# A change to a kernel

A Trainium2 kernel in raw Bass. Each change is traced through the code before it is run; then its result is given, and at the end why.

## The inputs

From the reference program:

~~~python
D_MODEL = 1024
BATCH = 1
SEQ = 512
DEPTH = 2
MIX_WIDTH = D_MODEL
CONV_WIDTH = MIX_WIDTH // 2
CONV_GROUPS = 8
CONV_K = 3
RET_HEADS = 4
RET_WIDTH = MIX_WIDTH - CONV_WIDTH
RET_HEAD_DIM = RET_WIDTH // RET_HEADS
CHUNK = 128
D_FF = 4 * D_MODEL
ROPE_BASE = 10000.0
EPS = 1e-6
N_MOD = 6
IN_SIZES = (CONV_WIDTH, CONV_WIDTH, CONV_WIDTH, RET_WIDTH, RET_WIDTH, RET_WIDTH, RET_WIDTH)
IN_COLS = sum(IN_SIZES)
IN_SPLITS = [int(s) for s in np.cumsum(IN_SIZES)[:-1]]
kernel_name = "hybrid_shortconv_retention_adaln_trunk"
_drawn_inputs = setup_inputs
def setup_inputs(seed: int = 0) -> dict:
    key = jax.random.key(seed)
    ks = jax.random.split(key, 14)
    f32 = jnp.float32
    x = jax.random.normal(ks[0], (BATCH, SEQ, D_MODEL), f32)
    c = jax.random.normal(ks[1], (BATCH, D_MODEL), f32)
    norm1_g = 1.0 + 0.05 * jax.random.normal(ks[2], (DEPTH, D_MODEL), f32)
    w_in = jax.random.normal(ks[3], (DEPTH, D_MODEL, IN_COLS), f32) * D_MODEL ** -0.5
    conv_w = jax.random.normal(ks[4], (DEPTH, CONV_K, CONV_WIDTH), f32) * CONV_K ** -0.5
    ret_norm_g = 1.0 + 0.05 * jax.random.normal(ks[5], (DEPTH, RET_WIDTH), f32)
    w_out = jax.random.normal(ks[6], (DEPTH, MIX_WIDTH, D_MODEL), f32) * MIX_WIDTH ** -0.5
    norm2_g = 1.0 + 0.05 * jax.random.normal(ks[7], (DEPTH, D_MODEL), f32)
    w_up = jax.random.normal(ks[8], (DEPTH, D_MODEL, D_FF), f32) * D_MODEL ** -0.5
    w_down = jax.random.normal(ks[9], (DEPTH, D_FF, D_MODEL), f32) * D_FF ** -0.5
    w_ada = jax.random.normal(ks[10], (DEPTH, D_MODEL, N_MOD * D_MODEL), f32) * (0.5 * D_MODEL ** -0.5)
    b_ada = 0.02 * jax.random.normal(ks[11], (DEPTH, N_MOD * D_MODEL), f32)
    final_g = 1.0 + 0.05 * jax.random.normal(ks[12], (D_MODEL,), f32)
    return {"x": x, "c": c, "norm1_g": norm1_g, "w_in": w_in, "conv_w": conv_w,
            "ret_norm_g": ret_norm_g, "w_out": w_out, "norm2_g": norm2_g,
            "w_up": w_up, "w_down": w_down, "w_ada": w_ada, "b_ada": b_ada,
            "final_g": final_g}
def setup_inputs(seed=0):
    import zlib
    import numpy as np
    out = dict(_drawn_inputs(seed))
    spreads = {}
    factors = {'ret_norm_g': 5.365}
    for name, (base, spread) in spreads.items():
        noise = np.random.default_rng([zlib.crc32(name.encode()), seed]).standard_normal(out[name].shape)
        drawn = base * np.exp(spread * noise) if base else spread * noise
        out[name] = __import__('jax').numpy.asarray(drawn.astype(out[name].dtype))
    for name, factor in factors.items():
        out[name] = (out[name] * factor).astype(out[name].dtype)
    return out
~~~

## The kernel

This version passes the check below. Parts that the changes do not touch are left out, as marked.

~~~python
from contextlib import ExitStack
import concourse.bass as bass
from concourse import mybir
P = 128
D = 1024
T = 512
DEPTH = 2
KT = D // P
HEADS = 4
EPS = 1e-6
SLOTS = 4
UNITS = 100
STEPS = UNITS // SLOTS
MODS = 6 * KT
TOKEN_TILES = T // P
HALVES = (slice(0, T // 2), slice(T // 2, T))
WHOLE = slice(0, T)
HALVES_D = (slice(0, D // 2), slice(D // 2, D))
# ... lines 19 to 21 left out
CHUNK = 4
# ... lines 23 to 35 left out
C_G1, C_G2, C_CONV, C_RET = 0, 8, 16, 28
PARAMS = 32
# ... lines 38 to 43 left out
def trunk(nc, xT, c_cols, weights, ada, params, bias, final_g, identity, tables, outT):
    with ExitStack() as ctx:
        def sb(name, shape, dt=F32):
            return ctx.enter_context(nc.sbuf_tensor(name, shape, dt))
        def sem(name):
            return ctx.enter_context(nc.semaphore(name))
        arena_at = -(-nc.sbuf_base // 32) * 32
        arena = sb("arena", [P, 16, D])
# ... lines 52 to 91 left out
        x = sb("x", [P, KT, T])
        h_hi = sb("h_hi", [P, KT, T], F32R)
        h_lo = sb("h_lo", [P, KT, T], F32R)
        w_raw = sb("w_raw", [P, SLOTS, D])
        w_hi = sb("w_hi", [P, SLOTS, D], F32R)
        w_lo = sb("w_lo", [P, SLOTS, D], F32R)
        ada_at = -(-nc.sbuf_base // 32) * 32
        ada_raw = sb("ada_raw", [P, SLOTS, D])
        s_hi = nc.alloc_sbuf_tensor_at("s_hi", [P, 4, T], F32R, offset=ada_at + 2 * D * 4)
        tab_at = -(-nc.sbuf_base // 32) * 32
        tab = sb("tab", [P, tables.shape[1]])
# ... lines 103 to 107 left out
        ident = sb("ident", [P, P])
        c_col = sb("c_col", [P, 2, KT])
        c_act = sb("c_act", [P, D])
        par = sb("par", [P, DEPTH * PARAMS])
        bia = sb("bia", [P, DEPTH * MODS])
        fin_g = sb("fin_g", [P, KT])
        mod = sb("mod", [P, MODS])
        ada_sum = sb("ada_sum", [P, 2])
# ... lines 116 to 121 stand in the diff
        eps = sb("eps", [P, 1])
        vsum = sb("vsum", [P, HEADS])
        ones = sb("ones", [P, P])
        mean_d = sb("mean_d", [P, 1])
        mean_e = sb("mean_e", [P, P], F32R)
        buf_a = sb("buf_a", [P, 2, T])
        buf_b = sb("buf_b", [P, 2, T])
        ring = [buf_a[:, 0, :], buf_a[:, 1, :], buf_b[:, 0, :], buf_b[:, 1, :]]
        ssum = sb("ssum", [P, T])
        std = sb("std", [P, TOKEN_TILES])
        rstd = sb("rstd", [P, TOKEN_TILES])
        z = sb("z", [P, T + 2])
        ps = ctx.enter_context(nc.psum_tensor("ps", [P, 8, T], F32))
# ... lines 135 to 137 left out
        STAT, RMS, O = 4, 5, 7
        OUT_BANK = ((6, 7, 0, 1), (2, 3, 6, 7))
        QK_BANK = (4, 5, 2, 3)
        LAST_BANK = ((0, 1, 2, 3, 6, 7, 0, 1), (2, 3, 6, 7, 2, 3, 6, 7))
        S1, S2, S3, S4 = range(4)
        T1, T2, T3, T4 = range(4)
        C11, M7, C12, C21 = range(4)
# ... lines 145 to 153 stand in the diff
        ada_in = [sem(f"ada_in{i}") for i in range(SLOTS)]
        consts = sem("consts")
        c_exp, c_step, c_ps, c_ready = sem("c_exp"), sem("c_step"), sem("c_ps"), sem("c_ready")
        w_hi_done = sem("w_hi_done")
        w_lo_done = sem("w_lo_done")
        pe_half = sem("pe_half")
        pe_unit = sem("pe_unit")
        ada_done = sem("ada_done")
        x_squared, x_added = sem("x_squared"), sem("x_added")
        sh_product, sh_summed, sh_ready = sem("sh_product"), sem("sh_summed"), sem("sh_ready")
        sc_summed = sem("sc_summed")
        mod_added = sem("mod_added")
        evac_act = sem("evac_act")
        evac_dve = sem("evac_dve")
        xs_hi, xs_lo = sem("xs_hi"), sem("xs_lo")
        sq_ready = sem("sq_ready")
        ssum_added = sem("ssum_added")
# ... lines 171 to 176 stand in the diff
        c2_added = sem("c2_added")
        s_raw, s_hi_done, s_split = sem("s_raw"), sem("s_hi_done"), sem("s_split")
        t_raw, t_hi_done, t_split = sem("t_raw"), sem("t_hi_done"), sem("t_split")
        rope_step = sem("rope_step")
        rope_done = sem("rope_done")
        v_ready, v_summed = sem("v_ready"), sem("v_summed")
        v_centered = sem("v_centered")
# ... lines 184 to 199 left out
        def _(sp):
            def load_weight(l, step, j, free=True):
                u = l * UNITS + step * SLOTS + (SLOTS + j)
                if free:
                    sp.wait_ge(w_lo_done, u + 1)
                sp.dma_start(w_raw[:, j, :], weights[bass.ds(below(u, DEPTH * UNITS), 1), :, :].rearrange("a p n -> p (a n)")
                             ).then_inc(w_in[j], 16)
            def load_ada(b, slot, since):
                sp.wait_ge(ada_done, b + (SLOTS - since + 1))
                sp.dma_start(ada_raw[:, slot, :],
                             ada[bass.ds(below(b + FIRST_MODS, DEPTH * MODS), 1), :, :].rearrange("a p n -> p (a n)")
                             ).then_inc(ada_in[slot], 16)
            def load_step(l, step, adas, b, since=SLOTS):
                for j in range(SLOTS):
                    load_weight(l, step, j)
                    for a in range(j * adas // SLOTS, (j + 1) * adas // SLOTS):
                        load_ada(b + a, a % since, since)
# ... lines 217 to 243 stand in the diff
                for j in range(SLOTS):
                    load_weight(l, 0, j, free=l > 0)
                if l < 1:
                    at = slice(HEADS * T, HEADS * T + 2 * T)
                    sp.dma_start(tab[:, at], tables[:, at]).then_inc(rope_in, 16)
                for j in range(SLOTS):
                    load_ada(b0 + j, j, SLOTS)
                at = slice(0, HEADS * T)
                sp.dma_start(tab[:, at], tables[:, at]).then_inc(decay_in, 16)
                load_step(l, 1, 4, b0 + 4)
                load_step(l, 2, 4, b0 + 8)
                with sp.Fori(0, HEADS) as i:
# ... lines 256 to 283 left out
            for half, at in enumerate(HALVES):
                for k in range(0, KT, 2):
                    sp.wait_ge(out_ready, half * KT + k + 2)
# ... lines 287 to 290 left out
        def _(pe):
# ... lines 292 to 297 left out
            def unit(u, j, bank, hi, lo, k0=0, first=True, last=True, high=w_hi, low=w_lo):
                pe.wait_ge(w_lo_done, u + (SLOTS + 1))
                for k in range(KT):
                    mm = three(bank, j, k, hi[:, k0 + k, :], lo[:, k0 + k, :], first and k == 0, last and k == KT - 1,
                               high=high, low=low)
                mm.then_inc(pe_unit, 1)
            def unit_half(j, bank, half, hi, lo, k0=0, first=True, last=True):
                for k in range(KT):
                    mm = three(bank, j, k, hi[:, k0 + k, :], lo[:, k0 + k, :], first and k == 0, last and k == KT - 1,
# ... lines 307 to 311 left out
            def mean_squares(n, half, added, tiles=2):
                pe.wait_ge(ssum_added, added + 2)
                for t in range(half * 2, half * 2 + tiles):
                    mm = nc.tensor.matmul(ps[:, STAT, t:t + 1], ssum[:, t * P:(t + 1) * P], mean_d[:],
                                          start=True, stop=True, skip_group_check=True)
                mm.then_inc(stat_ps, 1)
            def spread(n, half, at):
                pe.wait_ge(norm_r, n * 4 + half * 2)
                nc.tensor.matmul(ps[:, RMS, at], ones[:], ssum[:, at], start=True, stop=True).then_inc(rinv_ps, 1)
            def v_tile(k, t, units, start, last, own=False):
                a, b = units
                out = ps[:, t, a * P:b * P].rearrange("p (a n) -> p a n", n=P)
                hh, hl = h_hi[:, k, t * P:(t + 1) * P], h_lo[:, k, t * P:(t + 1) * P]
                high, low = (v_hi, v_lo) if own and b == 2 else (w_hi, w_lo)
                wh, wl = high[:, a:b, k * P:(k + 1) * P], low[:, a:b, k * P:(k + 1) * P]
                nc.tensor.matmul(out, hh, wh, start=start, stop=False, skip_group_check=True)
                nc.tensor.matmul(out, hh, wl, start=False, stop=False, skip_group_check=True)
                return nc.tensor.matmul(out, hl, wh, start=False, stop=last, skip_group_check=True)
            def v_end(k0, tiles, xs=None):
                for units in ((0, 2), (2, 4)):
                    for k in range(k0, KT):
                        if xs is not None and units[0] == 0:
                            pe.wait_ge(xs_lo, xs + (k + 1))
                        for t in tiles:
                            mm = v_tile(k, t, units, False, k == KT - 1, own=xs is not None)
# ... lines 337 to 339 left out
            def v_step(u, xs, n, added):
                for units in ((0, 2), (2, 4)):
                    for j in range(*units):
                        pe.wait_ge(w_lo_done, u + (j + SLOTS + 1))
                    for part in ([0, 1],) if units[0] == 0 else ([0], [1]):
                        for k in range(KT):
                            if units[0] == 0:
                                pe.wait_ge(xs_lo, xs + (k + 1))
                            for t in part:
                                mm = v_tile(k, t, units, units[0] == 0 and k == 0, k == KT - 1, own=True)
# ... lines 350 to 362 left out
            def first_step(u, xs, n, added):
# ... lines 364 to 387 left out
                for j in range(SLOTS):
                    for k in range(4, KT):
                        if j == 0:
                            pe.wait_ge(xs_lo, xs + (KT + k + 1))
                        mm = product(1, j, k)
                    mm.then_inc(pe_unit, 1)
            def down(u, u_split, evac, group):
                pe.wait_ge(xs_lo, u_split)
                for j in (2, 3):
# ... lines 397 to 399 left out
                    for m in range(2):
                        for k in range(CHUNK):
                            mm = three(2 * j + m, j, CHUNK * m + k, u_hi[:, CHUNK * group + k, :],
                                       u_lo[:, CHUNK * group + k, :], k == 0, k == CHUNK - 1)
                    mm.then_inc(pe_unit, 1)
            def down_half(j, half, evac):
                for m in (2 * j, 2 * j + 1):
                    bank = LAST_BANK[half][m]
# ... lines 408 to 411 left out
                    for k in range(CHUNK):
                        mm = three(bank, j, CHUNK * (m % 2) + k, u_hi[:, CHUNK + k, :], u_lo[:, CHUNK + k, :],
                                   k == 0, k == CHUNK - 1, HALVES[half])
                    if half and m % 2:
                        mm.then_inc(pe_unit, 1)
                    else:
                        mm.then_inc(pe_half, 1)
            def pair(u, l, p, evac):
                def product(bank, w_high, w_low, high, low, first=False):
                    out = ps[:, bank, HALVES[0]]
                    for k in range(4):
# ... lines 423 to 425 left out
                        mm = nc.tensor.matmul(out, wl, high(k), start=False, stop=k == 3, skip_group_check=True)
# ... lines 427 to 431 left out
                def mixed(bank, w_high, w_low, t, first=False):
                    return product(bank, w_high, w_low, lambda k: t_hi[:, t, k, :], lambda k: t_lo[:, t, k, :], first)
                pe.wait_ge(evac_act, evac)
                pe.wait_ge(c2_added, l * (2 * PAIRS) + p * 2 + 4)
                pe.wait_ge(w_lo_done, u + (SLOTS + 1))
# ... lines 437 to 446 left out
                pe.wait_ge(w_lo_done, u + (SLOTS + 2))
                mixed(C21, w_hi[:, 1, T:2 * T], w_lo[:, 1, T:2 * T], T4).then_inc(pair_ps, 1)
                pe.wait_ge(s_split, l * (4 * PAIRS) + p * 4 + 4)
                pe.wait_ge(pair_copied, l * (4 * PAIRS) + p * 4 + 4)
                product(C12, s_hi[:, S4, :], s_lo[:, S4, :], lambda k: h_hi[:, 4 + k, HALVES[1]],
                        lambda k: h_lo[:, 4 + k, HALVES[1]]).then_inc(pe_unit, 2)
            pe.sem_inc(pe_unit, SLOTS)
            pe.sem_inc(o_ps, 1)
            pe.wait_ge(consts, 1)
            for i in range(2):
# ... lines 457 to 473 stand in the diff
                for j in range(2 * SLOTS):
                    if j in (2, 3):
                        pe.wait_ge(v_centered, l * TOKEN_TILES + j)
                    elif j >= SLOTS:
                        pe.wait_ge(evac_act, ea + (EA_QK + j - SLOTS + 1))
                    early = l == 0 and j < 2
                    unit(u0 + (U_QK + j), j % SLOTS, QK_BANK[j % SLOTS], h_hi, h_lo,
                         high=v_hi if early else w_hi, low=v_lo if early else w_lo)
                with pe.Fori(0, HEADS) as h:
                    uh = u0 + h * SLOTS + U_HEAD
                    pe.wait_ge(evac_act, ea + h * 2 + (EA_HEAD - 1))
                    unit(uh, 0, 0, h_hi, h_lo)
# ... lines 486 to 488 left out
                    for jt in range(TOKEN_TILES - 1):
# ... lines 490 to 493 left out
                        for i, (k, q) in enumerate(((k_hi, q_hi), (k_hi, q_lo), (k_lo, q_hi))):
                            mm = nc.tensor.matmul(out, k[:, keys], q[:, queries], start=(i == 0), stop=(i == 2),
                                                  skip_group_check=True)
                        if jt != 2:
                            mm.then_inc(s_ps, 1)
                    nc.tensor.matmul(ps[:, S_BANK[3], S_COL[3]:S_COL[3] + P], k_last[:],
                                     qkT[:, bass.ds(h * 2, 1), 3 * P:T].rearrange("p a t -> p (a t)"),
                                     start=False, stop=True, skip_group_check=True).then_inc(s_ps, 1)
# ... lines 502 to 504 left out
                    for jt in range(TOKEN_TILES):
                        pe.wait_ge(s_ready, l * 16 + h * 4 + (jt + 1))
                        n = T - jt * P
                        mm = nc.tensor.matmul(ps[:, O, jt * P:T], v_cur[:, jt * P:(jt + 1) * P],
                                              s_T[:, S_AT[jt]:S_AT[jt] + n], start=(jt == 0), stop=(jt == 3),
                                              skip_group_check=True)
                    mm.then_inc(o_ps, 1)
# ... lines 512 to 518 left out
                for k0, k1 in ((0, 6), (6, KT)):
                    for j in range(SLOTS):
                        if k0 == 0:
                            pe.wait_ge(w_lo_done, u0 + (U_OUT + j + SLOTS + 1))
                        for k in range(k0, k1):
                            if j == 0:
                                pe.wait_ge(xs_lo, xs + (XS_Y + k + 1))
                            mm = three(j, j, k, y_hi[:, k, :], y_lo[:, k, :], k == 0, k == KT - 1)
# ... lines 527 to 572 left out
        def _(act):
# ... lines 574 to 585 left out
            def norm_root(n, half, tiles=2):
                act.wait_ge(stat_ps, n * 2 + half)
                t = slice(half * 2, half * 2 + 2) if tiles == 2 else slice(0, tiles)
                nc.scalar.activation(std[:, t], ps[:, STAT, t], ACT.Sqrt, bias=eps[:, 0:1]).then_inc(norm_std, 1)
            def high(n, which, half, k):
                shift = 2 * k if which == 0 else M_SH2 + k
                act.wait_ge(xr_ready, n * 16 + (half * KT + k - 7))
                nc.scalar.activation(h_hi[:, k, HALVES[half]], (xr_all[:, k, :] if which else ring[k % 4])[:, HALVES[half]],
                                     ACT.Identity,
                                     bias=mod[:, shift:shift + 1]).then_inc(xs_hi, 1)
            def square(added, s, xk, at=WHOLE):
                act.wait_ge(ssum_added, added + s + 1)
                nc.scalar.activation(buf_a[:, s % 2, at], xk, ACT.Square).then_inc(sq_ready, 1)
            def between(l, step, n, which, squares):
# ... lines 600 to 603 left out
                norm_root(n, 0)
                if which:
                    split_hi(l, step, 0)
                    split_hi(l, step, 1)
# ... lines 608 to 612 left out
                split_hi(l, step, 2)
# ... lines 614 to 616 left out
                split_hi(l, step, 3)
                norm_root(n, 1)
                for k in range(KT):
                    high(n, which, 1, k)
            act.sem_inc(std_ready, 1)
            act.wait_ge(c_in, 32)
            nc.scalar.activation(c_col[:, 1, :], c_col[:, 0, :], ACT.Exp, scale=-1.0).then_inc(c_exp, 1)
# ... lines 624 to 643 stand in the diff
                nc.scalar.activation(mod[:, 2 * k:2 * k + 1], sh_sum[:, k:k + 1], ACT.Identity,
                                     bias=bia[:, 2 * k:2 * k + 1]).then_inc(sh_ready, 1)
# ... lines 646 to 665 stand in the diff
                for j in range(SLOTS):
# ... lines 667 to 673 stand in the diff
                        nc.scalar.copy((w_hi if l else v_hi)[:, j, :], w_raw[:, j, :]).then_inc(w_hi_done, 1)
                    else:
                        split_hi(l, 0, j)
                if l > 0:
                    act.wait_ge(evac_dve, l * ED + 2)
                    for i in range(2):
                        nc.scalar.copy(ps[:, 6 + i, :], c_act[:, HALVES_D[i]]).then_inc(c_ready, 1)
                for i in range(2):
                    for j in range(SLOTS):
                        bank = QK_BANK[j]
                        pe_has(l, i * 4 + (U_QK + j))
                        act.wait_ge(rope_done, l * 8 + i * 4 + (j + 1))
                        nc.scalar.copy(buf_b[0:64, j % 2, :], ps[64:128, bank, :])
                        nc.scalar.copy(buf_b[64:128, j % 2, :], ps[0:64, bank, :])
                        nc.scalar.copy(buf_a[:, j % 2, :], ps[:, bank, :]).then_inc(evac_act, 1)
# ... lines 689 to 691 left out
                with act.Fori(0, HEADS) as h:
                    n = l * HEADS + h
                    pe_has(l, h * 4 + U_HEAD)
                    nc.scalar.activation(egr[:], ps[:, 0, :], ACT.Exp, scale=-1.0)
                    nc.scalar.copy(gr[:], ps[:, 0, :]).then_inc(evac_act, 1)
                    split_hi(l, h + 3, 0)
                    pe_has(l, h * 4 + (U_HEAD + 1))
                    nc.scalar.copy(cc, ps[:, 1, :]).then_inc(evac_act, 1)
# ... lines 700 to 702 left out
                    nc.scalar.activation(buf_a[:, 0, :], ps[:, O, :], ACT.Square).then_inc(osq_ready, 1)
                    act.wait_ge(osq_ready, n + 1)
                    nc.scalar.copy(osq_hi[:], buf_a[:, 0, :]).then_inc(osq_hi_done, 1)
                    split_hi(l, h + 3, 2)
                    act.wait_ge(var_ps, n + 1)
                    nc.scalar.activation(buf_a[:, 1, :], ps[:, STAT, :], ACT.Sqrt, bias=eps[:, 0:1]).then_inc(std_ready, 1)
# ... lines 709 to 711 left out
                    nc.scalar.copy(y_hi[:, bass.ds(h * 2, 1), :].rearrange("p a t -> p (a t)"), conv).then_inc(xs_hi, 1)
                    act.wait_ge(gate_step, n * 3 + 3)
                    nc.scalar.copy(y_hi[:, bass.ds(h * 2 + 1, 1), :].rearrange("p a t -> p (a t)"), buf_b[:, 1, :]
                                   ).then_inc(xs_hi, 1)
# ... lines 716 to 758 left out
                def pair_step(i, q):
                    p, step = i * 4 + q, i * 4 + (10 + q)
# ... lines 761 to 828 left out
        def _(dve):
# ... lines 830 to 835 left out
            def reduce_ada(use, slot, j, pair, by=c_act[:]):
# ... lines 837 to 839 left out
                nc.vector.tensor_tensor_reduce(out=ada_raw[:, slot, :], in0=ada_raw[:, slot, :], in1=by,
                                               scale=1.0, scalar=0.0, op0=ALU.mult, op1=ALU.add,
                                               accum_out=ada_sum[:, j:j + 1]).then_inc(ada_done, 1)
# ... lines 843 to 864 left out
            def norm_scale(n, half, tiles=2):
                t0 = half * 2 if tiles == 2 else 0
# ... lines 867 to 894 left out
            def between(l, step, xs, n, which, rest):
# ... lines 896 to 912 left out
                dve.wait_ge(w_lo_done, l * UNITS + (step * SLOTS + 2 * SLOTS + 2))
# ... lines 914 to 917 left out
            def final(half):
                at = HALVES[half]
                dve.wait_ge(fin_in, 16)
                dve.wait_ge(rinv_ps, 4 * DEPTH + half)
                for k in range(KT):
                    nc.vector.scalar_tensor_tensor(out=x[:, k, at], in0=x[:, k, at], scalar=fin_g[:, k:k + 1],
                                                   in1=rinv[:, at], op0=ALU.mult, op1=ALU.mult).then_inc(out_ready, 1)
            def qk_low(l, h):
                dve.wait_ge(qk_hi_done, l * HEADS + h + 1)
                nc.vector.tensor_tensor(q_lo[:], qkT[:, bass.ds(h * 2, 1), :].rearrange("p a t -> p (a t)"),
                                        q_hi[:].bitcast(F32), ALU.subtract)
                nc.vector.tensor_tensor(k_lo[:], qkT[:, bass.ds(h * 2 + 1, 1), :].rearrange("p a t -> p (a t)"),
                                        k_hi[:].bitcast(F32), ALU.subtract).then_inc(qk_split, 1)
            def center_v(l, i, t):
# ... lines 932 to 935 left out
                dve.wait_ge(v_centered, l * TOKEN_TILES + (i + 1))
                vp = ps[:, t, :].rearrange("p (h e) -> p h e", e=P)
                nc.vector.tensor_reduce(vsum[:], vp, AX_X, ALU.add).then_inc(v_summed, 1)
                dve.wait_ge(v_summed, l * TOKEN_TILES + (i + 1))
                nc.vector.scalar_tensor_tensor(
                    out=v_tok[:, :, t * P:(t + 1) * P], in0=vsum[:].unsqueeze(2).to_broadcast([P, HEADS, P]),
                    scalar=-1.0 / P, in1=vp, op0=ALU.mult, op1=ALU.add).then_inc(v_centered, 1)
            def residual(m, bank, gate_col, at=WHOLE):
# ... lines 944 to 950 stand in the diff
            dve.sem_inc(c2_added, 4)
            for s in (v_centered, o_read, conv_step):
                dve.sem_inc(s, 1)
            nc.vector.memset(eps[:], EPS)
            nc.vector.memset(z[:], 0.0)
            nc.vector.memset(mean_d[:], 1.0 / D)
            nc.vector.memset(ones[:], 1.0).then_inc(consts, 1)
            dve.wait_ge(c_exp, 1)
            nc.vector.tensor_scalar(c_col[:, 1, :], c_col[:, 1, :], 1.0, None, ALU.add).then_inc(c_step, 1)
            dve.wait_ge(c_step, 1)
            nc.vector.reciprocal(c_col[:, 1, :], c_col[:, 1, :]).then_inc(c_step, 1)
            dve.wait_ge(c_step, 2)
            nc.vector.tensor_tensor(c_col[:, 1, :], c_col[:, 0, :], c_col[:, 1, :], ALU.mult).then_inc(c_step, 1)
            dve.wait_ge(c_step, 3)
            for i in range(2):
                at = slice(i * TOKEN_TILES, (i + 1) * TOKEN_TILES)
                nc.vector.tensor_tensor(ada_raw[:, 0, HALVES_D[i]].rearrange("p (a b) -> p a b", b=P),
# ... lines 968 to 1035 stand in the diff
                    else:
                        split_lo(l, 0, j)
                for i in range(2):
                    center_v(l, i, 2 + i)
                    split_lo(l, 0, 2 + i)
                center_v(l, 2, 0)
                center_v(l, 3, 1)
                dve.wait_ge(c_ready, l * 2 + 2)
# ... lines 1044 to 1053 left out
                with dve.Fori(0, HEADS) as h:
                    n = l * HEADS + h
                    dve.wait_ge(decay_in, l * 16 + 16)
                    for jt in range(TOKEN_TILES):
# ... lines 1058 to 1074 left out
                    nc.vector.tensor_tensor(z[:, 2:T + 2], ps[:, 2, :], cc, ALU.mult).then_inc(evac_dve, 1)
# ... lines 1076 to 1129 left out
                def t_first():
# ... lines 1131 to 1135 left out
                    for k in range(4):
                        mm = nc.vector.scalar_tensor_tensor(out=t_of(T3, k), in0=xr_all[:, 4 + k, HALVES[1]],
# ... lines 1138 to 1140 left out
                def t_second():
                    for t, of, half, seen in ((T2, T1, 1, 2), (T4, T2, 0, 4)):
                        dve.wait_ge(t_raw, l * 5 + seen)
                        for k in range(4):
                            mm = nc.vector.scalar_tensor_tensor(out=t_of(t, k), in0=xr_all[:, 4 + k, HALVES[half]],
# ... lines 1146 to 1213 left out
                def pair_step(i, q):
                    p, step = i * 4 + q, i * 4 + (10 + q)
# ... lines 1216 to 1283 left out
                if l < DEPTH - 1:
                    for j in range(2):
                        dve.wait_ge(w_hi_done, l * UNITS + (25 * SLOTS + j + 1))
                        nc.vector.tensor_tensor(v_lo[:, j, :], w_raw[:, j, :], v_hi[:, j, :].bitcast(F32), ALU.subtract
                                                ).then_inc(w_lo_done, 1)
# ... lines 1289 to 1310 left out
        def _(pool):
            def clear_sum(n):
                pool.wait_ge(rinv_ps, n * 2 - 1)
                zero = z[:, 0:1].to_broadcast([P, T])
                nc.gpsimd.tensor_tensor(ssum[:], zero, zero, ALU.add).then_inc(ssum_clear, 1)
            def add_square(n, added, s, slot, at=WHOLE):
# ... lines 1317 to 1319 left out
                nc.gpsimd.tensor_tensor(ssum[:, at], ssum[:, at], buf_a[:, slot, at], ALU.add).then_inc(ssum_added, 1)
            def split_lo(l, step, j):
                pool.wait_ge(w_hi_done, l * UNITS + step * SLOTS + (SLOTS + j + 1))
                nc.gpsimd.tensor_tensor(w_lo[:, j, :], w_raw[:, j, :], w_hi[:, j, :].bitcast(F32), ALU.subtract
                                        ).then_inc(w_lo_done, 1)
            pool.sem_inc(ssum_added, 2)
            pool.sem_inc(rope_done, 2)
# ... lines 1327 to 1341 stand in the diff
            for l in range(DEPTH):
                def current(h, n, roped):
                    zero = z[:, 0:1].to_broadcast([P, T])
                    pool.wait_ge(rope_done, l * 8 + roped)
                    pool.wait_ge(o_ps, n + 1)
                    nc.gpsimd.tensor_tensor(k_last[:], qkT[:, bass.ds(h * 2 + 1, 1), 3 * P:T].rearrange("p a t -> p (a t)"),
                                            z[:, 0:1].to_broadcast([P, P]), ALU.add)
                    pool.wait_ge(v_centered, n + 2)
                    nc.gpsimd.tensor_tensor(v_cur[:], v_tok[:, bass.ds(h, 1), :].rearrange("p a t -> p (a t)"),
                                            zero, ALU.add).then_inc(cur_ready, 1)
                for j in range(2 * SLOTS):
                    a, b = buf_a[:, j % 2, :], buf_b[:, j % 2, :]
                    pool.wait_ge(evac_act, l * EA + (EA_QK + j + 1))
                    nc.gpsimd.tensor_tensor(a, a, cos, ALU.mult)
                    nc.gpsimd.tensor_tensor(b, b, sin, ALU.mult).then_inc(rope_step, 1)
                    pool.wait_ge(rope_step, l * 8 + (j + 1))
                    nc.gpsimd.tensor_tensor(qkT[:, j, :], a, b, ALU.add).then_inc(rope_done, 1)
# ... lines 1359 to 1363 left out
                for s in range(SQ_MIX):
                    if s == 8:
                        pool.wait_ge(w_lo_done, l * UNITS + (8 * SLOTS + 2 * SLOTS + 1))
# ... lines 1367 to 1379 left out
    half = P // 2
# ... lines 1381 to 1386 left out
    return np.ascontiguousarray(np.concatenate([p.astype(np.float32) for p in parts], axis=1))
# ... lines 1388 to 1390 left out
def weight_stream(w_in, w_out, w_up, w_down):
    import numpy as np
    units = []
    for l in range(DEPTH):
# ... lines 1395 to 1405 left out
        for c in range(1, CHUNKS + 1):
            below = [np.concatenate([down[m, CHUNK * (c - 1):CHUNK * c] for m in (2 * i, 2 * i + 1)]) for i in range(4)]
# ... lines 1408 to 1411 left out
    out = np.empty((len(units), P, KT, P), np.float32)
    for i, u in enumerate(units):
        out[i] = u.transpose(1, 0, 2)
    return out.reshape(len(units), P, D)
def kernel(x, c, norm1_g, w_in, conv_w, ret_norm_g, w_out, norm2_g, w_up, w_down, w_ada, b_ada, final_g):
    import numpy as np
    import concourse.bacc as bacc
    from concourse.bass_utils import run_bass_kernel_spmd
    cols = lambda a: np.asarray(a).reshape(-1, P).T
    params = []
    for l in range(DEPTH):
        params += [cols(norm1_g[l]), cols(norm2_g[l]),
                   np.asarray(conv_w[l]).reshape(3, HEADS, P).transpose(2, 1, 0).reshape(P, 12), cols(ret_norm_g[l])]
# ... lines 1425 to 1431 stand in the diff
        "params": np.concatenate(params, axis=1),
        "bias": cols(b_ada)[:, mods],
        "final_g": cols(final_g),
        "identity": np.eye(P, dtype=np.float32),
        "tables": shape_tables(),
    }
    arrays = {k: np.ascontiguousarray(v) for k, v in arrays.items()}
# ... lines 1439 to 1444 left out
    return np.ascontiguousarray(result.results[0]["outT"].reshape(D, T).T).reshape(1, T, D)
~~~

## The check

Each version is built for the chip and then run in the instruction-level simulator with its race detector on. The run must end, and the outputs must be finite and agree with the reference within bounds. A version can fail by a data race, a semaphore race, a deadlock, NaN or inf, wrong values, a read of memory that it has not written, or a refusal by the build. The simulator fills memory that was never written with NaN and refuses most reads of bytes that still belong to an earlier tile.

## Change 1, to the kernel above

~~~diff
--- before.py
+++ after.py
@@ -116,6 +116,7 @@
         sh_sum = sb("sh_sum", [P, KT])
         sc_sum = sb("sc_sum", [P, KT])
         sc_bias = sb("sc_bias", [P, KT])
+        sc_gain = sb("sc_gain", [P, KT])
         warm = sb("warm", [P, 1])
         gm = sb("gm", [P, 2, KT])
         sh_step = sb("sh_step", [P, 4])
@@ -145,9 +146,16 @@
         rinv = ps[:, RMS, :]
         c_row = ps[:, 6:8, :].rearrange("p a t -> p (a t)")
         squared = [ps[:, i, :] for i in range(4)]
-        xr = ps[:, STAT, :]
+        pair_banks = ps[:, STAT:RMS + 1, :].rearrange("p a t -> p (a t)")
+        first_rinv_all = pair_banks[:, T // 2:T // 2 + T]
+        first_rinv_at = [first_rinv_all[:, at] for at in HALVES]
+        first_stats = [pair_banks[:, 0:2], pair_banks[:, T + T // 2:T + T // 2 + 2]]
+        xr = ps[:, STAT:RMS + 1, :].rearrange("p a (h t) -> p (a h) t", h=2)[:, ::3, :]
+        xr_first = buf_a[:, 0, :]
+        def halved(a):
+            return a.rearrange("p (h t) -> p h t", h=2)
         c_in, par_in, fin_in, rope_in, decay_in = sem("c_in"), sem("par_in"), sem("fin_in"), sem("rope_in"), sem("decay_in")
-        x_in = [sem(f"x_in{i}") for i in range(2)]
+        x_in = [sem(f"x_in{i}") for i in range(4)]
         sh_in = [sem(f"sh_in{i}") for i in range(KT)]
         sc_in = [sem(f"sc_in{i}") for i in range(KT)]
         w_in = [sem(f"w_in{i}") for i in range(SLOTS)]
@@ -171,6 +179,8 @@
         ssum_clear = sem("ssum_clear")
         stat_ps, norm_std, norm_r, rinv_ps = sem("stat_ps"), sem("norm_std"), sem("norm_r"), sem("rinv_ps")
         gm_ready = sem("gm_ready")
+        first_stat, first_std, first_r, first_rinv = sem("first_stat"), sem("first_std"), sem("first_r"), sem("first_rinv")
+        first_xr, first_lo = sem("first_xr"), sem("first_lo")
         xr_ready = sem("xr_ready")
         pair_ps = sem("pair_ps")
         pair_copied = sem("pair_copied")
@@ -217,27 +227,31 @@
             sp.dma_start(c_col[:, 0, :], c_cols).then_inc(c_in, 16)
             sp.dma_start(ident[:], identity).then_inc(c_in, 16)
             def load_x(i):
-                sp.dma_start(x[:, 4 * i:4 * i + 4, :], xT[4 * i:4 * i + 4, :, :].rearrange("k p t -> p k t")
-                             ).then_inc(x_in[i], 16)
+                sp.dma_start(x[:, 2 * i:2 * i + 2, :], xT[:, 2 * i:2 * i + 2, :]).then_inc(x_in[i], 16)
             def load_shift(k):
                 sp.dma_start(arena[:, 2 * k, :], ada[2 * k, :, :]).then_inc(sh_in[k], 16)
             def load_scale(k):
                 sp.dma_start(arena[:, 2 * k + 1, :], ada[2 * k + 1, :, :]).then_inc(sc_in[k], 16)
-            load_x(0)
-            sp.dma_start(bia[:], bias).then_inc(par_in, 16)
-            sp.dma_start(par[:], params).then_inc(par_in, 16)
-            load_x(1)
+            def load_first(j):
+                sp.dma_start(w_raw[:, j, :], weights[j, :, :]).then_inc(w_in[j], 16)
+            for i in range(4):
+                load_x(i)
+                if i == 1:
+                    sp.dma_start(bia[:], bias).then_inc(par_in, 16)
+                    sp.dma_start(par[:], params).then_inc(par_in, 16)
             load_scale(0)
             load_shift(0)
-            for j in range(SLOTS):
-                sp.dma_start(w_raw[:, j, :], weights[j, :, :]).then_inc(w_in[j], 16)
-                if j == 1:
-                    load_scale(1)
-            for k in range(1, KT):
+            load_first(0)
+            load_first(1)
+            load_scale(1)
+            load_shift(1)
+            load_first(2)
+            load_first(3)
+            for k in range(2, KT):
+                load_scale(k)
                 load_shift(k)
-                if k + 1 < KT:
-                    load_scale(k + 1)
             sp.dma_start(fin_g[:], final_g).then_inc(fin_in, 16)
+            sp.wait_ge(first_lo, 2)
             sp.wait_ge(w_lo_done, 2 * SLOTS)
             for l in range(DEPTH):
                 b0 = l * MODS
@@ -457,17 +471,33 @@
                 pe.wait_ge(c_step, 4 + i)
                 nc.tensor.matmul(ps[:, 6 + i, :], ones[:], ada_raw[:, 0, i * T:(i + 1) * T], start=True, stop=True
                                  ).then_inc(c_ps, 1)
-            pe.wait_ge(x_added, KT - 1)
-            mean_squares(0, 0, 0, TOKEN_TILES)
-            spread(0, 1, WHOLE)
+            for half in range(2):
+                pe.wait_ge(x_added, KT - 1 + 2 * half)
+                for i in range(2):
+                    t = 2 * half + i
+                    mm = nc.tensor.matmul(first_stats[half][:, i:i + 1], ssum[:, t * P:(t + 1) * P], mean_d[:],
+                                          start=True, stop=True, skip_group_check=True)
+                mm.then_inc(stat_ps if half else first_stat, 1)
+            for half in range(2):
+                pe.wait_ge(norm_r if half else first_r, 2)
+                nc.tensor.matmul(first_rinv_at[half], ones[:], ssum[:, HALVES[half]], start=True, stop=True,
+                                 skip_group_check=True).then_inc(rinv_ps if half else first_rinv, 1)
             pe.wait_ge(c_ready, 2)
             pe.wait_ge(mean_ready, 1)
+            pe.wait_ge(first_lo, 2)
+            for t in range(TOKEN_TILES):
+                if t % 2 == 0:
+                    pe.wait_ge(xs_lo, t // 2 + 1)
+                v_tile(0, t, (0, 2), True, False)
+            pe.wait_ge(xs_lo, 4)
+            for t in range(TOKEN_TILES):
+                v_tile(1, t, (0, 2), False, False)
             pe.wait_ge(w_lo_done, 2 * SLOTS)
             for k in range(KT):
                 pe.wait_ge(xs_lo, 2 * k + 2)
                 if k < KT - 1:
                     for t in range(TOKEN_TILES):
-                        v_tile(k, t, (0, SLOTS), k == 0, False)
+                        v_tile(k, t, (2 if k < 2 else 0, SLOTS), False, False)
             v_end(KT - 1, range(TOKEN_TILES))
             for l in range(DEPTH):
                 u0, ea, ed, xs = l * UNITS, l * EA, l * ED, l * XS
@@ -624,20 +654,26 @@
             act.wait_ge(consts, 1)
             nc.scalar.activation(warm[:], eps[:], ACT.Sqrt)
             nc.scalar.activation(mean_e[:], ones[:], ACT.Copy, scale=1.0 / P).then_inc(mean_ready, 1)
-            for m in range(KT):
-                act.wait_ge(x_in[m // 4], 16)
+            def first_square(m, bank, at=WHOLE):
+                nc.scalar.activation((squared[bank] if m else ssum)[:, at], x[:, m, at], ACT.Square).then_inc(x_squared, 1)
+            for m in range(KT - 2):
+                act.wait_ge(x_in[m // 2], 16)
                 if m >= 4:
                     act.wait_ge(x_added, max(m - 4, 1))
-                nc.scalar.activation(squared[m % 4] if m else ssum[:], x[:, m, :], ACT.Square).then_inc(x_squared, 1)
-                if m == 3:
-                    for i in range(2):
-                        act.wait_ge(c_ps, i + 1)
-                        nc.scalar.copy(c_act[:, HALVES_D[i]], ps[:, 6 + i, :]).then_inc(c_ready, 1)
+                first_square(m, m % 4)
+            act.wait_ge(x_in[3], 16)
+            for half, at in enumerate(HALVES):
+                for m in (KT - 2, KT - 1):
+                    act.wait_ge(x_added, m - 4 + 2 * half)
+                    first_square(m, (m + 2 * half) % 4, at)
+            for i in range(2):
+                act.wait_ge(c_ps, i + 1)
+                nc.scalar.copy(c_act[:, HALVES_D[i]], ps[:, 6 + i, :]).then_inc(c_ready, 1)
             def first_split(j):
                 act.wait_ge(w_in[j], 16)
                 nc.scalar.copy(w_hi[:, j, :], w_raw[:, j, :]).then_inc(w_hi_done, 1)
             def first_shift(k):
-                act.wait_ge(sh_product, k)
+                act.wait_ge(sh_product, k + 1)
                 nc.scalar.activation(arena[:, 2 * k, :], arena[:, 2 * k, :], ACT.Identity,
                                      accum_out=sh_sum[:, k:k + 1]).then_inc(sh_summed, 1)
                 act.wait_ge(sh_summed, k + 1)
@@ -646,20 +682,31 @@
             def first_high(k):
                 act.wait_ge(xr_ready, k + 1)
                 act.wait_ge(sh_ready, k + 1)
-                nc.scalar.activation(h_hi[:, k, :], xr, ACT.Identity, bias=mod[:, 2 * k:2 * k + 1]
+                nc.scalar.activation(halved(h_hi[:, k, :]), xr, ACT.Identity, bias=mod[:, 2 * k:2 * k + 1]
                                      ).then_inc(xs_hi, 2)
+            def first_gain(k):
+                act.wait_ge(sc_summed, k + 3)
+                nc.scalar.activation(gm[:, 0, k:k + 1], sc_sum[:, k:k + 1], ACT.Identity, bias=sc_gain[:, k:k + 1],
+                                     scale=par[:, C_G1 + k:C_G1 + k + 1]).then_inc(gm_ready, 1)
             act.wait_ge(par_in, 32)
+            for half in range(2):
+                act.wait_ge(stat_ps if half else first_stat, 1)
+                nc.scalar.activation(std[:, 2 * half:2 * half + 2], first_stats[half], ACT.Sqrt, bias=eps[:, 0:1]
+                                     ).then_inc(norm_std if half else first_std, 1)
             first_split(0)
+            first_shift(0)
             first_split(1)
-            norm_root(0, 1, TOKEN_TILES)
-            act.wait_ge(norm_r, 1)
-            for t in range(TOKEN_TILES):
-                diag = nc.scalar.activation(ssum[:, t * P:(t + 1) * P], ident[:], ACT.Copy, scale=rstd[:, t:t + 1])
-            diag.then_inc(norm_r, 1)
+            act.wait_ge(sh_ready, 1)
+            for half, at in enumerate(HALVES):
+                act.wait_ge(xr_ready if half else first_xr, 1)
+                nc.scalar.activation(h_hi[:, 0, at], xr_first[:, at], ACT.Identity, bias=mod[:, 0:1]).then_inc(xs_hi, 1)
+            first_gain(1)
             first_split(2)
+            first_shift(1)
+            first_high(1)
             first_split(3)
-            first_high(0)
-            for k in range(1, KT):
+            for k in range(2, KT):
+                first_gain(k)
                 first_shift(k)
                 first_high(k)
             for l in range(DEPTH):
@@ -667,7 +714,7 @@
                     if j < 2:
                         act.wait_ge(w_in[j], l * (STEPS * 16) + 32)
                         if l == 0:
-                            act.wait_ge(sc_summed, 7)
+                            act.wait_ge(sc_summed, 8)
                             act.wait_ge(sh_summed, 7)
                         else:
                             act.wait_ge(pe_unit, l * U_LAST + (SLOTS + j + 1))
@@ -944,7 +991,7 @@
                 xm = x[:, bass.ds(m, 1), at].rearrange("p a t -> p (a t)")
                 nc.vector.scalar_tensor_tensor(out=xm, in0=ps[:, bank, at], scalar=mod[:, bass.ds(m + gate_col, 1)],
                                                in1=xm, op0=ALU.mult, op1=ALU.add).then_inc(evac_dve, 1)
-            dve.sem_inc(w_lo_done, SLOTS)
+            dve.sem_inc(w_lo_done, SLOTS + 2)
             dve.sem_inc(ada_done, SLOTS)
             dve.sem_inc(evac_dve, 2)
             dve.sem_inc(mod_added, KT)
@@ -968,68 +1015,88 @@
                                         ident[:].unsqueeze(1).to_broadcast([P, KT // 2, P]),
                                         c_col[:, 1, at].unsqueeze(2).to_broadcast([P, KT // 2, P]), ALU.mult
                                         ).then_inc(c_step, 1)
-            for m in range(1, KT):
-                if m == 4:
-                    dve.wait_ge(par_in, 32)
-                    nc.vector.tensor_scalar(sc_bias[:], bia[:, 1:2 * KT:2], 1.0, None, ALU.add).then_inc(sc_summed, 1)
+            for m in range(1, KT - 2):
                 dve.wait_ge(x_squared, m + 1)
                 if m > 1:
                     dve.wait_ge(x_added, m - 1)
                 nc.vector.tensor_tensor(ssum[:], ssum[:], squared[m % 4], ALU.add
                                         ).then_inc(x_added, 1)
-            dve.wait_ge(c_ready, 2)
+            for half, at in enumerate(HALVES):
+                for i in range(2):
+                    dve.wait_ge(x_squared, KT - 1 + 2 * half + i)
+                    dve.wait_ge(x_added, KT - 3 + 2 * half + i)
+                    nc.vector.tensor_tensor(ssum[:, at], ssum[:, at], squared[(2 + i + 2 * half) % 4][:, at], ALU.add
+                                            ).then_inc(x_added, 1)
             def first_scale(k):
                 dve.wait_ge(sc_in[k], 16)
                 nc.vector.tensor_tensor_reduce(out=arena[:, 2 * k + 1, :], in0=arena[:, 2 * k + 1, :], in1=c_row,
                                                scale=1.0, scalar=0.0, op0=ALU.mult, op1=ALU.add,
                                                accum_out=sc_sum[:, k:k + 1]).then_inc(sc_summed, 1)
-            def first_gain(k):
-                dve.wait_ge(sc_summed, k + 2)
-                nc.vector.tensor_scalar(gm[:, 0, k:k + 1], sc_sum[:, k:k + 1], sc_bias[:, k:k + 1],
-                                        par[:, C_G1 + k:C_G1 + k + 1], ALU.add, ALU.mult).then_inc(gm_ready, 1)
+            def first_diag(half):
+                step = norm_r if half else first_r
+                t0 = 2 * half
+                dve.wait_ge(norm_std if half else first_std, 1)
+                nc.vector.reciprocal(rstd[:, t0:t0 + 2], std[:, t0:t0 + 2]).then_inc(step, 1)
+                dve.wait_ge(step, 1)
+                nc.vector.tensor_tensor(ssum[:, HALVES[half]].rearrange("p (a b) -> p a b", b=P),
+                                        ident[:].unsqueeze(1).to_broadcast([P, 2, P]),
+                                        rstd[:, t0:t0 + 2].unsqueeze(2).to_broadcast([P, 2, P]), ALU.mult
+                                        ).then_inc(step, 1)
+            def first_split(j, done):
+                dve.wait_ge(w_hi_done, j + 1)
+                nc.vector.tensor_tensor(w_lo[:, j, :], w_raw[:, j, :], w_hi[:, j, :].bitcast(F32), ALU.subtract
+                                        ).then_inc(done, 1)
             def first_product(k):
-                if k == 0:
-                    dve.wait_ge(rinv_ps, 1)
-                else:
+                if k > 1:
                     dve.wait_ge(xs_lo, 2 * k)
                 dve.wait_ge(gm_ready, k + 1)
-                nc.vector.scalar_tensor_tensor(out=xr, in0=x[:, k, :], scalar=gm[:, 0, k:k + 1],
-                                               in1=rinv, op0=ALU.mult, op1=ALU.mult).then_inc(xr_ready, 1)
+                nc.vector.scalar_tensor_tensor(out=xr, in0=halved(x[:, k, :]), scalar=gm[:, 0, k:k + 1],
+                                               in1=halved(first_rinv_all), op0=ALU.mult, op1=ALU.mult
+                                               ).then_inc(xr_ready, 1)
             def first_low(k):
                 dve.wait_ge(xs_hi, 2 * k + 2)
-                nc.vector.scalar_tensor_tensor(out=h_lo[:, k, :], in0=xr, scalar=mod[:, 2 * k:2 * k + 1],
-                                               in1=h_hi[:, k, :].bitcast(F32), op0=ALU.add, op1=ALU.subtract
+                nc.vector.scalar_tensor_tensor(out=halved(h_lo[:, k, :]), in0=xr, scalar=mod[:, 2 * k:2 * k + 1],
+                                               in1=halved(h_hi[:, k, :].bitcast(F32)), op0=ALU.add, op1=ALU.subtract
                                                ).then_inc(xs_lo, 2)
-            def first_split(j):
-                dve.wait_ge(w_hi_done, j + 1)
-                nc.vector.tensor_tensor(w_lo[:, j, :], w_raw[:, j, :], w_hi[:, j, :].bitcast(F32), ALU.subtract
-                                        ).then_inc(w_lo_done, 1)
+            dve.wait_ge(par_in, 32)
+            nc.vector.tensor_scalar(sc_bias[:], bia[:, 1:2 * KT:2], 1.0, None, ALU.add).then_inc(sc_summed, 1)
+            dve.wait_ge(sc_summed, 1)
+            nc.vector.tensor_tensor(sc_gain[:], sc_bias[:], par[:, C_G1:C_G1 + KT], ALU.mult).then_inc(sc_summed, 1)
+            dve.wait_ge(c_ready, 2)
             first_scale(0)
-            first_gain(0)
-            dve.wait_ge(sh_in[0], 16)
-            nc.vector.tensor_tensor_reduce(out=arena[:, 0, :], in0=arena[:, 0, :], in1=c_row,
-                                           scale=1.0, scalar=0.0, op0=ALU.mult, op1=ALU.add,
-                                           accum_out=sh_sum[:, 0:1]).then_inc(sh_summed, 1)
-            dve.wait_ge(norm_std, 1)
-            nc.vector.reciprocal(rstd[:], std[:]).then_inc(norm_r, 1)
-            dve.wait_ge(sh_summed, 1)
-            nc.vector.tensor_scalar(mod[:, 0:1], sh_sum[:, 0:1], bia[:, 0:1], None, ALU.add).then_inc(sh_ready, 1)
+            first_diag(0)
+            first_diag(1)
+            dve.wait_ge(sc_summed, 3)
+            nc.vector.tensor_scalar(gm[:, 0, 0:1], sc_sum[:, 0:1], sc_bias[:, 0:1], par[:, C_G1:C_G1 + 1],
+                                    ALU.add, ALU.mult).then_inc(gm_ready, 1)
+            dve.wait_ge(gm_ready, 1)
+            for half, at in enumerate(HALVES):
+                dve.wait_ge(rinv_ps if half else first_rinv, 1)
+                nc.vector.scalar_tensor_tensor(out=xr_first[:, at], in0=x[:, 0, at], scalar=gm[:, 0, 0:1],
+                                               in1=first_rinv_at[half], op0=ALU.mult, op1=ALU.mult
+                                               ).then_inc(xr_ready if half else first_xr, 1)
             first_scale(1)
-            first_gain(1)
-            first_split(2)
-            first_product(0)
-            first_low(0)
-            for k in range(1, KT):
+            for half, at in enumerate(HALVES):
+                dve.wait_ge(xs_hi, half + 1)
+                nc.vector.scalar_tensor_tensor(out=h_lo[:, 0, at], in0=xr_first[:, at], scalar=mod[:, 0:1],
+                                               in1=h_hi[:, 0, at].bitcast(F32), op0=ALU.add, op1=ALU.subtract
+                                               ).then_inc(xs_lo, 1)
+            first_split(1, first_lo)
+            first_product(1)
+            first_split(2, w_lo_done)
+            first_low(1)
+            first_scale(2)
+            first_split(3, w_lo_done)
+            for k in range(2, KT):
                 first_product(k)
                 if k + 1 < KT:
                     first_scale(k + 1)
-                    first_gain(k + 1)
                 first_low(k)
             for l in range(DEPTH):
                 for j in range(2):
                     if l == 0:
                         dve.wait_ge(sh_summed, 8)
-                        dve.wait_ge(sc_summed, 9)
+                        dve.wait_ge(sc_summed, 10)
                         dve.wait_ge(w_hi_done, SLOTS + j + 1)
                         nc.vector.tensor_tensor(v_lo[:, j, :], w_raw[:, j, :], v_hi[:, j, :].bitcast(F32), ALU.subtract
                                                 ).then_inc(w_lo_done, 1)
@@ -1327,15 +1394,14 @@
             def first_split(j):
                 pool.wait_ge(w_hi_done, j + 1)
                 nc.gpsimd.tensor_tensor(w_lo[:, j, :], w_raw[:, j, :], w_hi[:, j, :].bitcast(F32), ALU.subtract
-                                        ).then_inc(w_lo_done, 1)
+                                        ).then_inc(first_lo, 1)
             def first_shift(k):
                 pool.wait_ge(sh_in[k], 16)
                 nc.gpsimd.tensor_tensor(arena[:, 2 * k, :], arena[:, 2 * k, :], c_act[:], ALU.mult
                                         ).then_inc(sh_product, 1)
+            pool.wait_ge(c_ready, 2)
+            first_shift(0)
             first_split(0)
-            first_split(1)
-            first_split(3)
-            pool.wait_ge(c_ready, 2)
             for k in range(1, KT):
                 first_shift(k)
             pool.wait_ge(rope_in, 16)
@@ -1425,7 +1491,7 @@
     mods = [half * KT + k for k in range(KT) for half in range(2)] + list(range(2 * KT, MODS))
     mods = [l * MODS + m for l in range(DEPTH) for m in mods]
     arrays = {
-        "xT": np.asarray(x)[0].T.reshape(KT, P, T),
+        "xT": np.asarray(x)[0].T.reshape(KT, P, T).transpose(1, 0, 2),
         "c_cols": cols(c),
         "weights": weight_stream(*(np.asarray(w) for w in (w_in, w_out, w_up, w_down))),
         "ada": np.asarray(w_ada).transpose(0, 2, 1).reshape(DEPTH * MODS, P, D)[mods],
~~~

### Trace

1. Hunks in order.
 - Allocations: `sc_gain` [P, 8], 32 bytes a partition.
 - Views: `pair_banks` flattens PSUM banks 4 and 5. New `first_rinv_at`, `first_stats`, a strided `xr`, `xr_first` in `buf_a`, `halved`; four `x_in`.
 - Semaphores: `first_stat`, `first_std`, `first_r`, `first_rinv`, `first_xr`, `first_lo`.
 - Sync queue: x in four loads from a [P, KT, T] `xT`, reordered loads, a wait on `first_lo`.
 - PE: statistics and spread per half, early `v_tile` for k 0 and 1 on units (0, 2).
 - ACT: half squares for m 6 and 7, `c_act` copies later, `first_gain`, all shifts, h_hi of k 0 by halves.
 - DVE: `w_lo_done` starts at 6; half adds, diagonals, `sc_gain`, slot splits 1, 2, 3.
 - Pool: shift 0 added, split 0 only.
 - Host: `xT` transposed to (P, KT, T).

2. Geometry. `first_rinv_all` is flat columns 256..767: half 0 is bank 4 columns 256..511, half 1 is bank 5 columns 0..255. `first_stats[0]` is bank 4 columns 0..1 and `first_stats[1]`, at 768, is bank 5 columns 256..257. `xr` takes (a h) indices 0 and 3: bank 4 columns 0..255 and bank 5 columns 256..511. `xr` and rinv are disjoint, each [P, 2, 256], with h matching. The stats lie under `xr`, so they must be consumed before `first_product(1)`; step 5 covers that.

3. Squares. Does ACT overwrite a bank still to be added? For half 0, m 6 waits `x_added` 2 and writes bank 2 (last read by add m 2); m 7 waits 3, bank 3. For half 1, m 6 waits 4 and writes bank 0 (read by add m 4); m 7 waits 5, bank 1 (add m 5). Every value is that add's own count. DVE reads banks `(2 + i + 2 * half) % 4` = 2, 3, 0, 1 after `x_squared` 7, 8, 9, 10, which are 6 plus 1..4. The `x_added` waits 5, 6, 7, 8 order its in-place sums. No bank is shared by ACT and DVE at one time.

4. PE waits `x_added` 7, then 9: five whole adds plus two per half. At 7, columns 0..255 of `ssum` are final, and the half 1 adds touch only 256..511, while PE reads tiles 0 and 1. Total increments are 9, so no hang there.

5. Statistics on banks 4 and 5. PE writes stats 0 (bank 4), then stats 1 (bank 5). ACT reads bank 4 after `first_stat` while PE may write bank 5. The Trainium skill's PSUM page makes two engines on one bank and quadrant a collision; here the banks differ. PE writes rinv half 0 into bank 4 only after `first_r` 2, which follows DVE's wait on `first_std`, hence ACT's read. Half 1 into bank 5 waits `norm_r` 2, which follows `norm_std`. DVE may read rinv half 0 in bank 4 meanwhile, again another bank. `first_product(1)` comes after `rinv_ps` and both diagonals, so the stats are dead.

6. `first_diag` writes `ssum` in place. Half 0 follows `first_std`, thus PE's two reads; half 1 follows `norm_std`. The reciprocal to multiply dependence on DVE is waited by `dve.wait_ge(step, 1)`. ident times rstd along the partition gives the same diagonal as the removed ACT copies; ident was loaded before `c_exp`. The totals stay `norm_r` 2, `stat_ps` 1, `norm_std` 1, `rinv_ps` 1, so later `n * 4 + half * 2` thresholds fit. Pool's `clear_sum(1)` waits `rinv_ps` 1, the later of two matmuls that complete in program order.

7. Gain. `sc_summed` is 1 (bias), 2 (`sc_gain`), then 3 + k per scale. DVE waits 3 for gm 0; ACT waits k + 3. The formula sc_sum * g + (1 + b) * g is unchanged in value. `gm_ready` has two producers: can ACT's increment stand in for DVE's? ACT's first needs `sc_summed` 4, from scale 1, issued after DVE's own `wait_ge(gm_ready, 1)`. Ordered. The changed 8 and 10 equal the old 7 and 9 plus one.

8. Shifts. Pool multiplies row 2k after `sh_in[k]` and `c_ready` 2; ACT waits `sh_product` k + 1. `sh_summed` and `sh_ready` reach 8, now all from ACT, matching waits 7 and 8. Row reuse by `v_hi`, `v_lo` is guarded as before: after 7 shifts and 6 scales, or all.

9. h of k 0. DVE writes `xr_first` halves with `first_xr` and `xr_ready` 1; ACT raises `xs_hi` 1, 2; DVE raises `xs_lo` 1, 2. PE waits `t // 2 + 1`: 1 for tiles 0 and 1, 2 for tiles 2 and 3. For k 1 the values are `xr_ready` 2, `xs_hi` 4, `xs_lo` 4. A middle trip, k 4: product waits `xs_lo` 8, `gm_ready` 5; high waits `xr_ready` 5; low waits `xs_hi` 10. Last: 16, what PE waits. `buf_a` is overwritten only once later PE units, behind `xs_lo`, are done.

10. ACT against DVE in banks 4 and 5: `first_high(k)` reads after the product; `first_low(k)` follows `xs_hi`; the next product follows low. They never overlap. `first_product` has one PSUM input, `first_low` one. Scales read banks 6 and 7 after `c_ready` 2, so ACT's copies are over.

11. Weights. `w_lo_done` is 6 plus DVE splits 2 and 3 = 8; `first_lo` is Pool split 0 plus DVE split 1 = 2, and is only waited at its total. Could 8 be met without slots 0 and 1? PE and the sync queue wait `first_lo` 2 first. Slot reload, `free=False` at layer 0, is therefore safe.

12. PE accumulation. For k 0, `v_tile(0, t, (0, 2), True, False)` clears the whole bank's bits and sets columns 0..255. Later `(2, SLOTS)` for k 0 has start false: columns 256..511 have clear bits, so the first matmul overwrites and the following add. The PSUM page states that rule. Units (0, 2) get k 0, 1 early, 2..6 in the loop, 7 in `v_end`; units (2, 4) get 0..7. None is doubled. Banks 0..3 still held squares, but `xs_lo` follows the adds.

13. Deadlock check, DVE and ACT. DVE: scale 0, diagonals, gm 0, products by half, scale 1, low halves, split 1, product 1 (needs ACT gain 1, which needs only scale 1), split 2 (ACT split 2 follows gain 1), low 1 (ACT high 1 needs product 1, already issued), scale 2, split 3 (ACT split 3 follows high 1). From k 2, ACT gain k needs scale k, issued one trip earlier. Pool's split 0 needs ACT split 0, which precedes ACT's wait on shift 0; Pool's shift 0 comes first. No cycle.

14. Loads and space. `x_in[m // 2]` matches two rows per load, and the host array agrees with `xT[:, 2 * i:2 * i + 2, :]`. The tensor's declaration is in left-out lines. The SBUF total cannot be formed from the printed lines; growth is 32 bytes.

15. Weighing: no fault found. The riskiest new access is PE writing rinv half 1 while DVE reads half 0; separate banks in `first_rinv_at` close it, with `norm_r` 2 covering ACT. The remaining doubt is left-out lines. Forecast: the version passes.

Verdict before the run: it passes the check (chance of passing: 88 in 100).

### Result

The version passed the check. It also gave the right result on a Trainium2 chip.

## Why change 1 passed

A near version failed with a data race:

~~~text
PsumBankConflict: PSUM bank conflict (core 0): DVE READ(ps) and the earlier Activation WRITE(ps) both use PSUM bank 2, partitions 0-31, and nothing orders them: the earlier instruction is Activation instruction #12 and engine DVE is only synchronized with Activation instructions through #10.
Prior Instruction I-5483 : ACT Activation out=[dt.float32@ps_set+1280:[[4096, 128], [1, 256]]] in=[dt.float32@x_set+3328:[[4096, 128], [1, 256]], 0, 1, 0] func=ActivationFunctionType.Square  update:S[x_squared]++1
[cut]
~~~

From that version to this one:

~~~diff
--- before.py
+++ after.py
@@ -655,16 +655,16 @@
             nc.scalar.activation(warm[:], eps[:], ACT.Sqrt)
             nc.scalar.activation(mean_e[:], ones[:], ACT.Copy, scale=1.0 / P).then_inc(mean_ready, 1)
-            def first_square(m, at=WHOLE):
-                nc.scalar.activation((squared[m % 4] if m else ssum)[:, at], x[:, m, at], ACT.Square).then_inc(x_squared, 1)
+            def first_square(m, bank, at=WHOLE):
+                nc.scalar.activation((squared[bank] if m else ssum)[:, at], x[:, m, at], ACT.Square).then_inc(x_squared, 1)
             for m in range(KT - 2):
                 act.wait_ge(x_in[m // 2], 16)
                 if m >= 4:
                     act.wait_ge(x_added, max(m - 4, 1))
-                first_square(m)
+                first_square(m, m % 4)
             act.wait_ge(x_in[3], 16)
-            act.wait_ge(x_added, 3)
-            for at in HALVES:
+            for half, at in enumerate(HALVES):
                 for m in (KT - 2, KT - 1):
-                    first_square(m, at)
+                    act.wait_ge(x_added, m - 4 + 2 * half)
+                    first_square(m, (m + 2 * half) % 4, at)
             for i in range(2):
                 act.wait_ge(c_ps, i + 1)
@@ -1026,5 +1026,5 @@
                     dve.wait_ge(x_squared, KT - 1 + 2 * half + i)
                     dve.wait_ge(x_added, KT - 3 + 2 * half + i)
-                    nc.vector.tensor_tensor(ssum[:, at], ssum[:, at], squared[2 + i][:, at], ALU.add
+                    nc.vector.tensor_tensor(ssum[:, at], ssum[:, at], squared[(2 + i + 2 * half) % 4][:, at], ALU.add
                                             ).then_inc(x_added, 1)
             def first_scale(k):
@@ -1063,5 +1063,5 @@
             dve.wait_ge(sc_summed, 1)
             nc.vector.tensor_tensor(sc_gain[:], sc_bias[:], par[:, C_G1:C_G1 + KT], ALU.mult).then_inc(sc_summed, 1)
-            dve.wait_ge(c_ps, 2)
+            dve.wait_ge(c_ready, 2)
             first_scale(0)
             first_diag(0)
~~~

The easiest place to break is the last four squares. ACT writes m 6 and 7 by halves while DVE is still adding earlier squares out of the same four banks.

`first_square(m, (m + 2 * half) % 4, at)` puts half 0 in banks 2 and 3 and half 1 in banks 0 and 1. Each write waits on `act.wait_ge(x_added, m - 4 + 2 * half)`, which gives 2, 3, 4, 5: the counts of adds m 2, 3, 4 and 5, the last readers of banks 2, 3, 0 and 1. DVE reads by the same formula, so no bank is reused before its reader is done.

The near version kept `squared[m % 4]` for both halves, behind one `act.wait_ge(x_added, 3)`. ACT instruction #12 in the message reads x at 3328 = 6·512 + 256 and writes ps at 1280 = 2·512 + 256: m 6, half 1, bank 2. DVE was ordered only through #10, which by count is m 6, half 0, so the read is the half 0 add. The columns are disjoint but the bank is the same.

The deciding rule is in the message and on the PSUM page of the Trainium skill: two engines must be ordered by bank and quadrant, not by address.

The trace in hindsight. The forecast was right. Step 3 decided it: waits 2, 3, 4, 5 for banks 2, 3, 0, 1, and DVE reads after `x_squared` 7 to 10, all confirmed by recount. Step 15 named the rinv halves as riskiest; that access is sound, but the near run broke at the squares that step 3 had closed. The pass settles the doubts about the undisplayed `xT` declaration and the SBUF total in step 14. The reuse of arena rows in step 8 and of `buf_a` in step 9 rested partly on left-out lines.

To carry over. When a PSUM producer is split into column halves to overlap with its reader, check the banks rather than the columns: each half needs its own bank, or a wait on the last reader of the bank it reuses.
